# Sharing the low-part split of the plain FFN weight tiles between GpSimd and the Vector engine

A Trainium2 kernel in raw Bass, reviewed for correctness before it was run.

## The reference

~~~python
import jax, jax.numpy as jnp
from jax import lax
import numpy as np
D_MODEL = 1024
BATCH = 1
SEQ = 512
DEPTH = 2
DEC_BATCH = 8
DEC_SEQ = 16
PAST_LEN = 256
CHUNK = 64
N_HEADS = 8
HEAD_DIM = 64
ATT_W = N_HEADS * HEAD_DIM
IDX_HEADS = 4
IDX_DIM = 64
TOPK_MAX = 256
CONV_W = 512
CONV_K = 3
D_FF = 2816
Q_BLOCK = 64
ROPE_THETA = 10000.0
EPS = 1e-6
NEG = -1e30
IDX_SCALE = (IDX_DIM ** -0.5) * (IDX_HEADS ** -0.5)
IN_SIZES = (ATT_W, ATT_W, ATT_W, IDX_HEADS * IDX_DIM, IDX_DIM, IDX_HEADS, CONV_W, CONV_W, CONV_W, 2 * D_MODEL)
W_IN_COLS = sum(IN_SIZES)
kernel_name = 'dsa_shortconv_macaron_stream_step'
def rms_norm(x, g):
    xf = x.astype(jnp.float32)
    y = xf * lax.rsqrt(jnp.mean(xf * xf, axis=-1, keepdims=True) + EPS)
    return (y * g.astype(jnp.float32)).astype(x.dtype)
def half_swiglu(x, g, w_up, w_down):
    h = rms_norm(x, g)
    a, b = jnp.split(h @ w_up, 2, axis=-1)
    return x + 0.5 * ((jax.nn.silu(a) * b) @ w_down)
def rope(x, pos):
    half = x.shape[-1] // 2
    freqs = ROPE_THETA ** (-jnp.arange(half, dtype=jnp.float32) / half)
    ang = pos.astype(jnp.float32)[:, None] * freqs[None, :]
    cos = jnp.cos(ang)[:, None, :]
    sin = jnp.sin(ang)[:, None, :]
    xf = x.astype(jnp.float32)
    x1, x2 = xf[..., :half], xf[..., half:]
    return jnp.concatenate([x1 * cos - x2 * sin, x1 * sin + x2 * cos], axis=-1).astype(x.dtype)
def dsa_attend(q, qi, wi, k_all, v_all, ki_all, q_pos, k_pos, top_k):
    B = q.shape[0]
    s_idx = jnp.einsum('bthd,bsd->bths', qi, ki_all).astype(jnp.float32)
    score = jnp.einsum('bths,bth->bts', jax.nn.relu(s_idx), wi.astype(jnp.float32)) * IDX_SCALE
    q_chunk = q_pos // CHUNK
    k_chunk = k_pos // CHUNK
    adm = k_chunk[None, :] <= q_chunk[:, None]
    score = jnp.where(adm[None], score, NEG)
    _, idx = lax.top_k(score, top_k)
    valid = k_chunk[idx] <= q_chunk[None, :, None]
    bidx = jnp.arange(B)[:, None, None]
    k_sel = k_all[bidx, idx]
    v_sel = v_all[bidx, idx]
    logits = jnp.einsum('bthd,btkhd->bhtk', q, k_sel).astype(jnp.float32) * (HEAD_DIM ** -0.5)
    logits = jnp.where(valid[:, None], logits, NEG)
    p = jax.nn.softmax(logits, axis=-1).astype(v_sel.dtype)
    return jnp.einsum('bhtk,btkhd->bthd', p, v_sel)
def sparse_attention(q, qi, wi, k_all, v_all, ki_all, q_pos, k_pos, top_k):
    B, T = q.shape[0], q.shape[1]
    if T <= Q_BLOCK:
        return dsa_attend(q, qi, wi, k_all, v_all, ki_all, q_pos, k_pos, top_k)
    nb = T // Q_BLOCK
    def blk(a):
        return jnp.moveaxis(a.reshape((B, nb, Q_BLOCK) + a.shape[2:]), 1, 0)
    xs = (blk(q), blk(qi), blk(wi), q_pos.reshape(nb, Q_BLOCK))
    out = lax.map(lambda s: dsa_attend(s[0], s[1], s[2], k_all, v_all, ki_all, s[3], k_pos, top_k), xs)
    return jnp.moveaxis(out, 0, 1).reshape(B, T, N_HEADS, HEAD_DIM)
def split_cols(p):
    offs = []
    acc = 0
    for s in IN_SIZES[:-1]:
        acc += s
        offs.append(acc)
    return jnp.split(p, offs, axis=-1)
def layer(x, pos, k_past, v_past, ki_past, conv_past,
          ffn1_norm, ffn1_up, ffn1_down, mix_norm, w_in, conv_w, w_branch, w_out,
          ffn2_norm, ffn2_up, ffn2_down):
    B, T, _ = x.shape
    x = half_swiglu(x, ffn1_norm, ffn1_up, ffn1_down)
    h = rms_norm(x, mix_norm)
    q, k, v, qi, ki, wi, cb, cc, cx, gates = split_cols(h @ w_in)
    q = rope(q.reshape(B, T, N_HEADS, HEAD_DIM), pos)
    k = rope(k.reshape(B, T, N_HEADS, HEAD_DIM), pos)
    v = v.reshape(B, T, N_HEADS, HEAD_DIM)
    qi = rope(qi.reshape(B, T, IDX_HEADS, IDX_DIM), pos)
    ki = rope(ki[:, :, None, :], pos)[:, :, 0, :]
    u = cc * cx
    if k_past is None:
        k_all, v_all, ki_all = k, v, ki
        k_pos = pos
        conv_prev = jnp.zeros((B, CONV_K - 1, CONV_W), u.dtype)
    else:
        k_all = jnp.concatenate([k_past, k], axis=1)
        v_all = jnp.concatenate([v_past, v], axis=1)
        ki_all = jnp.concatenate([ki_past, ki], axis=1)
        k_pos = jnp.arange(k_all.shape[1])
        conv_prev = conv_past
    top_k = min(TOPK_MAX, k_all.shape[1] // 4)
    o_att = sparse_attention(q, qi, wi, k_all, v_all, ki_all, pos, k_pos, top_k).reshape(B, T, ATT_W)
    u_pad = jnp.concatenate([conv_prev, u], axis=1)
    y_conv = conv_w[0] * u_pad[:, 0:T]
    for j in range(1, CONV_K):
        y_conv = y_conv + conv_w[j] * u_pad[:, j:j + T]
    o_conv = cb * y_conv
    y_a = o_att @ w_branch[:ATT_W]
    y_b = o_conv @ w_branch[ATT_W:]
    g_a, g_b = jnp.split(jax.nn.sigmoid(gates), 2, axis=-1)
    x = x + (g_a * y_a + g_b * y_b) @ w_out
    x = half_swiglu(x, ffn2_norm, ffn2_up, ffn2_down)
    return x, k, v, ki, u_pad[:, -(CONV_K - 1):]
def setup_inputs(seed: int = 0) -> dict:
    key = jax.random.key(seed)
    ks = jax.random.split(key, 20)
    f = jnp.float32
    def w(k, shape, fan_in):
        return jax.random.normal(k, shape, f) * (fan_in ** -0.5)
    def gain(k, shape):
        return 1.0 + 0.01 * jax.random.normal(k, shape, f)
    return {
        'x_prompt': jax.random.normal(ks[0], (BATCH, SEQ, D_MODEL), f),
        'x_sample': jax.random.normal(ks[1], (DEC_BATCH, DEC_SEQ, D_MODEL), f),
        'cache_k': jax.random.normal(ks[2], (DEPTH, DEC_BATCH, PAST_LEN, N_HEADS, HEAD_DIM), f),
        'cache_v': jax.random.normal(ks[3], (DEPTH, DEC_BATCH, PAST_LEN, N_HEADS, HEAD_DIM), f),
        'cache_kidx': jax.random.normal(ks[4], (DEPTH, DEC_BATCH, PAST_LEN, IDX_DIM), f),
        'state_conv': jax.random.normal(ks[5], (DEPTH, DEC_BATCH, CONV_K - 1, CONV_W), f),
        'ffn1_norm': gain(ks[6], (DEPTH, D_MODEL)),
        'ffn1_up': w(ks[7], (DEPTH, D_MODEL, 2 * D_FF), D_MODEL),
        'ffn1_down': w(ks[8], (DEPTH, D_FF, D_MODEL), D_FF),
        'mix_norm': gain(ks[9], (DEPTH, D_MODEL)),
        'w_in': w(ks[10], (DEPTH, D_MODEL, W_IN_COLS), D_MODEL),
        'conv_w': w(ks[11], (DEPTH, CONV_K, CONV_W), CONV_K),
        'w_branch': w(ks[12], (DEPTH, ATT_W + CONV_W, D_MODEL), ATT_W),
        'w_out': w(ks[13], (DEPTH, D_MODEL, D_MODEL), D_MODEL),
        'ffn2_norm': gain(ks[14], (DEPTH, D_MODEL)),
        'ffn2_up': w(ks[15], (DEPTH, D_MODEL, 2 * D_FF), D_MODEL),
        'ffn2_down': w(ks[16], (DEPTH, D_FF, D_MODEL), D_FF),
        'final_norm': gain(ks[17], (D_MODEL,)),
    }
def reference(x_prompt, x_sample, cache_k, cache_v, cache_kidx, state_conv,
              ffn1_norm, ffn1_up, ffn1_down, mix_norm, w_in, conv_w, w_branch, w_out,
              ffn2_norm, ffn2_up, ffn2_down, final_norm):
    pos_p = jnp.arange(x_prompt.shape[1])
    pos_s = cache_k.shape[2] + jnp.arange(x_sample.shape[1])
    xp, xs = x_prompt, x_sample
    kp, vp, kip, cp = [], [], [], []
    kss, vss, kis, cs = [], [], [], []
    for i in range(DEPTH):
        wts = (ffn1_norm[i], ffn1_up[i], ffn1_down[i], mix_norm[i], w_in[i], conv_w[i],
               w_branch[i], w_out[i], ffn2_norm[i], ffn2_up[i], ffn2_down[i])
        xp, k1, v1, ki1, c1 = layer(xp, pos_p, None, None, None, None, *wts)
        xs, k2, v2, ki2, c2 = layer(xs, pos_s, cache_k[i], cache_v[i], cache_kidx[i], state_conv[i], *wts)
        kp.append(k1); vp.append(v1); kip.append(ki1); cp.append(c1)
        kss.append(k2); vss.append(v2); kis.append(ki2); cs.append(c2)
    y_prompt = rms_norm(xp, final_norm)
    y_sample = rms_norm(xs, final_norm)
    return (y_prompt, y_sample,
            jnp.stack(kp), jnp.stack(vp), jnp.stack(kip), jnp.stack(cp),
            jnp.stack(kss), jnp.stack(vss), jnp.stack(kis), jnp.stack(cs))
_drawn_inputs = setup_inputs
def setup_inputs(seed=0):
    import zlib
    import numpy as np
    out = dict(_drawn_inputs(seed))
    spreads = {}
    factors = {'ffn1_norm': 4.025,
     'ffn2_norm': 51.784,
     'final_norm': 188.797,
     'mix_norm': 3.648,
     'cache_k': 3.185,
     'cache_v': 4.357}
    for name, (base, spread) in spreads.items():
        noise = np.random.default_rng([zlib.crc32(name.encode()), seed]).standard_normal(out[name].shape)
        drawn = base * np.exp(spread * noise) if base else spread * noise
        out[name] = __import__('jax').numpy.asarray(drawn.astype(out[name].dtype))
    for name, factor in factors.items():
        out[name] = (out[name] * factor).astype(out[name].dtype)
    return out
~~~

## The kernel before

This version passed the check below.

Parts that the change does not touch are left out, as marked.

~~~python
from contextlib import ExitStack
import numpy as np
import concourse.bass as bass
from concourse import mybir
D_MODEL, SEQ, DEPTH, STREAMS, NEW, PAST = 1024, 512, 2, 8, 16, 256
HEADS, HD, ATT_W = 8, 64, 512
IDX_HEADS, CONV_W, D_FF = 4, 512, 2816
EPS = 1e-6
TOP_PROMPT = min(256, SEQ // 4)
TOP_STREAM = min(256, (PAST + NEW) // 4)
P = 128
T = SEQ + STREAMS * NEW
KEYS = PAST + NEW
HALF = T // 2
KB = D_MODEL // P
TT = T // P
FB = D_FF // P
GROUPS = [6, 6, 6, 4]
AB = ATT_W // P
CB = CONV_W // P
PLAIN = 3
DVE_JOBS = 4
SPLIT_GROUPS = 3
HIDDEN = list(range(6)) + [6 * g + i for g in range(1, SPLIT_GROUPS) for i in (0, 3, 1, 4, 2, 5)] + list(range(6 * SPLIT_GROUPS, FB))
JOBS = [("up", p) for p in range(PLAIN, 7)] + [("down", d) for d in range(KB // 2)]
# ... lines 26 to 28 left out
NJ = len(JOBS)
UPS, DOWNS = FB - PLAIN, SPLIT_GROUPS * KB // 2
assert NJ % 2 and UPS + DOWNS == NJ
LAST = GROUPS[SPLIT_GROUPS]
LAST_AT = FB - LAST
GROUP_AT = [sum(2 * n + KB for n in GROUPS[:g]) for g in range(len(GROUPS) + 1)]
WAITING = tuple(6 * g for g in range(1, SPLIT_GROUPS + 1))
# ... lines 36 to 57 left out
FFN_WEIGHTS = 2 * FB + KB * len(GROUPS)
FFN_TILES = 2 * PLAIN + KB
FFN_RES = 2 * PLAIN + KB
Q_AT, V_AT = 3, 3 + 2 * AB + 1
PROJ = V_AT + KB // 2 + 3 * CB
PROJ_RES = 3 + 2 * AB + 1 + 3 * CB
MIX_TILES = PROJ + 3 * KB + KB
FFN1_AT, MIX_AT, FFN2_AT = 0, FFN_TILES, FFN_TILES + MIX_TILES
GATE_AT = MIX_AT + PROJ
OUT_AT = GATE_AT + 3 * KB
WEIGHTS = 2 * FFN_WEIGHTS + MIX_TILES
TILES = 2 * FFN_TILES + MIX_TILES
MIX_RES, GATE_RES = FFN_RES, FFN_RES + PROJ_RES
OUT_RES, FFN2_RES = GATE_RES + 2 * KB, GATE_RES + 3 * KB
RESULTS = FFN2_RES + FFN_RES
ALL_TILES = DEPTH * WEIGHTS
NEG = -1e30
TAKEN = -3.0e38
MASK = -float(2 ** 100)
IDX_UNITS = [(t, h) for t in (3, 2, 1) for h in range(IDX_HEADS)] + [(4, h) for h in range(IDX_HEADS)]
IDX_COLS = {1: 2 * P, 2: 3 * P, 3: 4 * P, 4: PAST + P}
SLOTS = IDX_COLS[4] + (-TOP_STREAM) % 8
ROUNDS = {1: TOP_PROMPT // 8, 2: TOP_PROMPT // 8, 3: TOP_PROMPT // 8, 4: (TOP_STREAM + 7) // 8}
NROUNDS = max(ROUNDS.values())
ATT_UNITS, ITEMS = [], []
# ... lines 83 to 88 left out
NU, NI, PAIRS = len(ATT_UNITS), len(ITEMS), HEADS // 2
ITEM_OF = [i for i, units in enumerate(ITEMS) for _ in units]
PROMPT_BEFORE = [sum(k == "prompt" for k, _, _ in ATT_UNITS[:u]) for u in range(NU)]
CONV_AT, CONV_RES = GATE_AT - 3 * CB, GATE_RES - 3 * CB
assert GATE_AT % 2 == FFN_TILES % 2 == PLAIN * 2 % 2 == TILES % 2 == RESULTS % 2 == MIX_AT % 2 == MIX_RES % 2 == CONV_AT % 2 == CONV_RES % 2 == 0
EARLY_CONV = 6
HALF_TILES = (Q_AT, Q_AT + 1)
UNITS_AFTER = [0, 0, 0, 1, 1, 2, 2, 2]
SPREAD_AFTER = 1
BOTH_TILES = 5
SUM_BEFORE = 5
PART = T // 4
BEFORE_V = 5
LATE_CONV = 3 * CB - EARLY_CONV
ACT_SQUARES = 5
Y_PARTS = [(0, 0, 2), (0, 2, 4)] + [(_j, 0, 4) for _j in range(1, KB - 1)] + [(KB - 1, 0, 2), (KB - 1, 2, 4)]
SUM_ORDER = ((0, 1, 5), (2, 6, 3, 7, 4))
WARM_UP = 3
DOUBLE = 30
PIECES = [[] for _ in range(NU + 3)]
# ... lines 109 to 112 left out
LATE_DEAL = {_t: ((2, 4 if _t == 2 else 3), (4, 5), 5) if _t < 4 else ((1, 2), (3, 4), 3) for _t in range(LATE_CONV)}
LATE_DONE = {_s: _t for _s in range(NU + 3) for _t, _c in PIECES[_s] if _c == KB - 1}
F = mybir.dt.float32
R = mybir.dt.float32r
B16 = mybir.dt.bfloat16
ALU = mybir.AluOpType
ACT = mybir.ActivationFunctionType
AX = mybir.AxisListType.X
def build(nc, wts, x_in, gains_in, cos_in, sin_in, ident_in, bmask_in, convw_in, state_in,
          kcache_in, vcache_in, kidx_in, y_out, k_out, v_out, ki_out, conv_out):
    ctx = ExitStack()
    with ctx:
# ... lines 125 to 216 left out
        G_AT = {"T1": 0, "T3": 1, "T2": 2, "T4": 3}
# ... lines 218 to 244 left out
        lin = [ctx.enter_context(nc.psum_tensor(f"lin{i}", [P, 2, 512], F)) for i in range(2)]
        bank = ctx.enter_context(nc.psum_tensor("bank", [P, 4, 512], F))
# ... lines 247 to 261 left out
        class Signal:
            def __init__(self, name, per_layer, ahead=0):
                self.sem = ctx.enter_context(nc.semaphore(name))
# ... lines 265 to 267 left out
        raw_in = [ctx.enter_context(nc.semaphore(f"raw_in{i}")) for i in range(2)]
        consts_in = ctx.enter_context(nc.semaphore("consts_in"))
        gains_landed = ctx.enter_context(nc.semaphore("gains_landed"))
        x_landed = [ctx.enter_context(nc.semaphore(f"x_landed{j}")) for j in range(KB)]
# ... lines 272 to 308 left out
        first_squares = ctx.enter_context(nc.semaphore("first_squares"))
        more_squares = ctx.enter_context(nc.semaphore("more_squares"))
        gain_in_place = ctx.enter_context(nc.semaphore("gain_in_place"))
# ... lines 312 to 382 left out
        half_left = ctx.enter_context(nc.semaphore("half_left"))
        half_squared = ctx.enter_context(nc.semaphore("half_squared"))
        y_scaled = ctx.enter_context(nc.semaphore("y_scaled"))
        y_stored = ctx.enter_context(nc.semaphore("y_stored"))
        ident_in_place = ctx.enter_context(nc.semaphore("ident_in_place"))
        ones_set = ctx.enter_context(nc.semaphore("ones_set"))
# ... lines 389 to 408 left out
        NCONST = 2
        @block.sync
        def _(sp):
            for j in range(KB):
                if j in (0, 2):
                    s = j // 2
                    sp.dma_start(w_raw[:, s, :], wts[s]).then_inc(raw_in[s], 16)
                sp.dma_start(x[:, j, :], x_in[:, j, :]).then_inc(x_landed[j], 16)
            for dst, src in ((ident[:, :], ident_in), (bmask_f[:, :], bmask_in)):
                sp.dma_start(dst, src).then_inc(consts_in, 16)
            def load(L, n, weight, after_odd=None, cols=KB * P):
                if after_odd is None:
                    sp.wait_ge(lo_ready.sem, lo_ready.count(L, n - 1))
                else:
                    pair_free(L, after_odd)
                sp.dma_start(w_raw[:, n % 2, 0:cols], wts[L * WEIGHTS + weight][:, 0:cols]).then_inc(raw_in[n % 2], 16)
            def pair_free(L, q):
                sp.wait_ge(strip_ready["S3"].sem, strip_ready["S3"].count(L, q + 1))
# ... lines 427 to 438 left out
            load_job(0, 0, 0)
            def load_ffn(L, f, n0, w0):
                for n in range(2, 2 * PLAIN):
                    load(L, n0 + n, w0 + n)
                q, n1 = f * NJ, n0 + 2 * PLAIN
                for k in range(1, NJ):
                    if k == 1:
                        sp.wait_ge(lo_ready.sem, lo_ready.count(L, n1))
                    load_job(L, q + k, w0)
                for j in range(KB):
# ... lines 449 to 465 left out
        def _(pool):
            def low(L, k, i=0, half=None, tokens=None, alone=False, all_cols=KB * P):
                cols = slice(0, all_cols) if half is None else slice(half * KB * P // 2, (half + 1) * KB * P // 2)
                pool.wait_ge(hi_ready.sem, hi_ready.count(L, k + 1) + 2 * i)
                if tokens:
                    pool.wait_ge(h_ready.sem, h_ready.count(L, tokens - KB))
# ... lines 472 to 474 left out
                if half != 0 or alone:
                    ins.then_inc(lo_ready.sem, 1)
            def normalise(L, u):
                n = unit_columns(u)
                pool.wait_ge(inv_done.sem, inv_done.count(L, u + 1))
                p_ = probs[u % 3][:, 0:n]
                nc.gpsimd.tensor_tensor(p_, p_, inv[:, u % 3:u % 3 + 1].to_broadcast([P, n]),
                                        ALU.mult).then_inc(prob_done.sem, 1)
            def weigh_past(L, ct):
                st, sc, first = state[:, ct, :, :], past[:, ct, :, :], past[:, CB, :, 0:1]
                w = [convw[:, ct, i:i + 1].unsqueeze(2).to_broadcast([P, STREAMS, 2 - i]) for i in range(2)]
                if ct == 0:
                    pool.wait_ge(layer_in.sem, layer_in.count(L, 48))
                    pool.wait_ge(idx_products.sem, idx_products.count(L, len(IDX_UNITS)))
                else:
                    pool.wait_ge(conv_past.sem, conv_past.count(L, 4 * ct))
                nc.gpsimd.tensor_tensor(sc, st, w[0], ALU.mult).then_inc(conv_past.sem, 1)
                nc.gpsimd.tensor_tensor(first, st[:, :, 1:2], w[1], ALU.mult).then_inc(conv_past.sem, 1)
                pool.wait_ge(conv_past.sem, conv_past.count(L, 4 * ct + 2))
                nc.gpsimd.tensor_tensor(sc[:, :, 0:1], sc[:, :, 0:1], first, ALU.add).then_inc(conv_past.sem, 2)
            def convolve(L, ct, part_=None):
                u0, u1, y = tmp[:, 1, :], tap1[:, :], tmp[:, 2, :]
                u0s, u1s, ys = [z[:, SEQ:T].rearrange("p (b t) -> p b t", t=NEW) for z in (u0, u1, y)]
                pool.wait_ge(conv_scaled.sem, conv_scaled.count(L, ct + 1))
                steps = [(y[:, 1:SEQ], u1[:, 0:SEQ - 1], 0), (ys[:, :, 1:NEW], u1s[:, :, 0:NEW - 1], 0),
                         (y[:, 2:SEQ], u0[:, 0:SEQ - 2], 1), (ys[:, :, 2:NEW], u0s[:, :, 0:NEW - 2], 2),
                         (ys[:, :, 0:2], past[:, ct, :, :], 4)]
                for out, src, after in {None: steps, 0: steps[:2], 1: steps[2:]}[part_]:
                    if after:
                        pool.wait_ge(conv_step.sem, conv_step.count(L, 5 * ct + after))
                    if after == 4:
                        pool.wait_ge(conv_past.sem, conv_past.count(L, 4 * ct + 4))
                    nc.gpsimd.tensor_tensor(out, out, src, ALU.add).then_inc(conv_step.sem, 1)
            def gate_conv(L, ct):
                pool.wait_ge(conv_step.sem, conv_step.count(L, 5 * ct + 5))
                pool.wait_ge(evacuated.sem, evacuated.count(L, CONV_RES + 3 * ct + 3))
                nc.gpsimd.tensor_tensor(tmp[:, 2, :], tmp[:, 0, :], tmp[:, 2, :], ALU.mult).then_inc(conv_gated.sem, 1)
            def low_strip(L, q, name):
                block_ = {"A11": 0, "A12": 1, "A22": 3}[name]
                k = job(q)[1]
                cols = slice(0, width(k))
                pool.wait_ge(strip_hi_done[name].sem, strip_hi_done[name].count(L, q + 1))
                nc.gpsimd.tensor_tensor(strip_lo[name][:, cols], raw_pair[k % 2][:, block_, cols],
                                        strip_hi[name][:, cols].bitcast(F), ALU.subtract).then_inc(strip_ready[name].sem, 1)
            def ffn(L, f, n0):
                n, q = n0 + 2 * PLAIN, f * NJ
                for k in range(n0, n):
                    low(L, k, tokens=(2, KB)[k] if L == f == 0 and k < 2 else None)
                for k in range(NJ):
                    if DVE_JOBS <= k + 1 < NJ:
                        low_strip(L, q + k + 1, "A11")
                    if k >= DVE_JOBS:
                        low_strip(L, q + k, "A22")
                    if DVE_JOBS <= k + 1 < NJ:
                        low_strip(L, q + k + 1, "A12")
                for k in range(KB):
                    low(L, n + k, all_cols=LAST * P)
            for L in range(DEPTH):
                ffn(L, 0, FFN1_AT)
                for k in range(Q_AT + 3):
                    if k in HALF_TILES:
                        low(L, MIX_AT + k, half=0, alone=True)
                    else:
                        low(L, MIX_AT + k)
                with pool.Fori(0, (CONV_AT - MIX_AT - Q_AT - 3) // 2) as i:
                    for k in range(2):
                        low(L, MIX_AT + Q_AT + 3 + k, i)
                for k in range(3):
                    low(L, CONV_AT + k)
                weigh_past(L, 0)
                low(L, CONV_AT + 3)
                convolve(L, 0)
                low(L, CONV_AT + 4)
                gate_conv(L, 0)
                low(L, CONV_AT + 5)
                weigh_past(L, 1)
                low(L, CONV_AT + 6)
                convolve(L, 1, part_=0)
                for step in range(NU + 8):
                    if 1 <= step <= NU and ATT_UNITS[step - 1][0] == "prompt":
                        normalise(L, step - 1)
                    if step == 2:
                        convolve(L, 1, part_=1)
                    if step in (3, 4):
                        low(L, CONV_AT + EARLY_CONV + 1, half=step - 3)
                    if step == 7:
                        gate_conv(L, 1)
                    if step == 8:
                        weigh_past(L, 2)
                    for ago in range(1, 7):
                        if step - ago not in LATE_DONE:
                            continue
# ... lines 567 to 585 left out
        def _(pe):
# ... lines 587 to 593 left out
            def linear(L, n, m, s, hi, lo, blocks=KB, before_last=None, out=None, after_block=None, frees_rows=False):
                out = res(s) if out is None else out
                pe.wait_ge(evacuated.sem, evacuated.count(L, m - 1))
                pe.wait_ge(lo_ready.sem, lo_ready.count(L, n + 1))
                for c in range(blocks):
                    if before_last and c == blocks - 1:
# ... lines 600 to 606 left out
            def first_linear(L, n, m, p):
                s = n % 2
                pe.wait_ge(evacuated.sem, evacuated.count(L, m - 1))
                pe.wait_ge(lo_ready.sem, lo_ready.count(L, n + 1))
                for c in range(KB):
                    if c == SUM_BEFORE:
# ... lines 613 to 616 left out
            def value_tile(L, j):
                n = MIX_AT + V_AT + j
                pe.wait_ge(lo_ready.sem, lo_ready.count(L, n + 1))
                for c in range(2):
                    w = [z[:, n % 2, c * ATT_W:(c + 1) * ATT_W] for z in (w_hi, w_lo)]
# ... lines 622 to 656 left out
            def opening_pair():
# ... lines 658 to 662 left out
                for c in range(KB):
                    pe.wait_ge(h_hi_done.sem, h_hi_done.count(0, c + 1 - KB))
                    if c == 0:
                        pe.wait_ge(hi_ready.sem, hi_ready.count(0, 1))
                    half_products(0, w_hi, h_hi, c, first=c == 0)
                    if 2 <= c < BOTH_TILES:
# ... lines 669 to 673 left out
                    if c == 1:
                        pe.wait_ge(hi_ready.sem, hi_ready.count(0, 2))
                        for b in range(2):
                            half_products(1, w_hi, h_hi, b, first=b == 0)
# ... lines 678 to 680 left out
                for s in range(2):
                    for c in range(BOTH_TILES, KB) if s else ():
                        half_products(s, w_hi, h_hi, c)
                        half_products(s, w_hi, h_lo, c)
                    pe.wait_ge(lo_ready.sem, lo_ready.count(0, s + 1))
                    for c in range(KB):
                        ins = half_products(s, w_lo, h_hi, c, last=c == KB - 1)
# ... lines 688 to 802 left out
            def jobs(L, f, q, m):
# ... lines 804 to 814 left out
                m3(L, q + NJ - 1)
            def ffn(L, f, n0, m0):
                q = f * NJ
                if L == f == 0:
# ... lines 819 to 826 left out
                with pe.Fori(0, KB // 2) as i:
                    pe.wait_ge(g_ready.sem, g_ready.count(L, f * FB + FB - 2))
                    for s in range(2):
                        pe.wait_ge(evacuated.sem, evacuated.count(L, m0 + s - 1 + 2 * i))
                        pe.wait_ge(lo_ready.sem, lo_ready.count(L, n0 + s + 1 + 2 * i))
                        for c in range(LAST):
                            if s == 0 and c >= LAST - 2:
# ... lines 834 to 935 left out
            for L in range(DEPTH):
# ... lines 937 to 954 left out
                for part_ in range(2):
                    pe.wait_ge(lo_ready.sem, lo_ready.count(L, n + 1))
                    for c in range(KB // 2):
                        b = KB // 2 * part_ + c
# ... lines 959 to 991 left out
                for step in range(NU + 3):
# ... lines 993 to 998 left out
                    def piece(tile, c):
                        n, m = CONV_AT + EARLY_CONV + tile, CONV_RES + EARLY_CONV + tile
                        if c == 0:
                            pe.wait_ge(evacuated.sem, evacuated.count(L, m if tile else m - 1))
                            pe.wait_ge(lo_ready.sem, lo_ready.count(L, n + 1))
                        ins = passes(res(0), n % 2, c, h_hi[:, c, :], h_lo[:, c, :], c == 0, c == KB - 1)
                        if c == KB - 1:
# ... lines 1006 to 1015 left out
                with pe.Fori(0, KB // 2) as jj:
                    pe.wait_ge(evacuated.sem, evacuated.count(L, GATE_RES))
                    for j2 in range(2):
                        for s in range(2):
# ... lines 1020 to 1022 left out
                            ring = (3 * j2 + s) % 2
                            pe.wait_ge(lo_ready.sem, lo_ready.count(L, GATE_AT + 1 + 3 * j2 + s + 6 * jj))
                            for c in range(KB):
                                ins = passes(res(s), ring, c, h_hi[:, c, :], h_lo[:, c, :], c == 0, c == KB - 1)
                            ins.then_inc(tile_done.sem, 1)
                        ring = (3 * j2 + 2) % 2
                        pe.wait_ge(o_att_lo.sem, o_att_lo.count(L, AB))
                        pe.wait_ge(lo_ready.sem, lo_ready.count(L, GATE_AT + 3 + 3 * j2 + 6 * jj))
                        pe.wait_ge(mixed.sem, mixed.count(L, 3 * j2 + 6 * jj))
                        for part_ in range(2):
# ... lines 1033 to 1048 left out
        def _(act):
            def split(L, k, i=0, step=2, cols=KB * P):
                s = k % 2
                act.wait_ge(tile_done.sem, L * TILES + (k - 1) + (step * i))
                act.wait_ge(raw_in[s], L * (8 * TILES) + 16 * (k // 2 + 1) + (8 * step) * i)
                nc.scalar.activation(w_hi[:, s, 0:cols], w_raw[:, s, 0:cols], ACT.Copy).then_inc(hi_ready.sem, 1)
            def norm_block(L, p, j):
                if (L, p) != (DEPTH - 1, 3):
# ... lines 1057 to 1066 left out
            def root(L, p):
                act.wait_ge(mean_done.sem, mean_done.count(L, p))
                nc.scalar.activation(root_, mean, ACT.Sqrt).then_inc(root_done.sem, 1)
            def closing(L, n0, m0, p, next_q=None, cols=KB * P):
                for j in range(KB):
                    more = (L, p) != (DEPTH - 1, 3) or j + 2 < KB
# ... lines 1073 to 1351 left out
            def first_split(s):
                act.wait_ge(raw_in[s], 16)
                nc.scalar.activation(w_hi[:, s, :], w_raw[:, s, :], ACT.Copy).then_inc(hi_ready.sem, 1)
            def first_hi(j):
                act.wait_ge(x_landed[j], 16)
# ... lines 1357 to 1530 left out
        def _(dve):
# ... lines 1532 to 1542 left out
            def lo_block(L, p, j):
                dve.wait_ge(h_hi_done.sem, h_hi_done.count(L, (p - 1) * KB + j + 1))
                nc.vector.scalar_tensor_tensor(out=h_lo[:, j, :], in0=x[:, j, :], scalar=gain[:, j:j + 1],
                                               in1=h_hi[:, j, :].bitcast(F), op0=ALU.mult,
                                               op1=ALU.subtract).then_inc(h_ready.sem, 1)
            def norm_block(L, p, j):
                if (L, p) == (DEPTH - 1, 3):
# ... lines 1550 to 1570 left out
            def take_r(L, p):
                dve.wait_ge(spread_done.sem, spread_done.count(L, p))
                nc.vector.tensor_copy(quarters(r[:, :]), spread_out).then_inc(r_ready.sem, 1)
            def closing(L, n0, m0, p, factor, next_q=None):
                arm(3 * L + p)
                dve.wait_ge(armed.sem, armed.count(L, p))
                for j in range(KB):
                    dve.wait_ge(tile_done.sem, tile_done.count(L, n0 + j + 1))
                    if (L, p, j) == (DEPTH - 1, 3, KB - 1):
                        for half, signal in enumerate((half_left, evacuated.sem)):
# ... lines 1581 to 1623 left out
            def lo_strip(L, q, name):
# ... lines 1625 to 1630 left out
                nc.vector.tensor_tensor(strip_lo[name][:, cols], src, strip_hi[name][:, cols].bitcast(F),
                                        ALU.subtract).then_inc(strip_ready[name].sem, 1)
            def add_m1(L, f, q):
                dve.wait_ge(first_m1_kept.sem, first_m1_kept.count(L, f + 1))
# ... lines 1635 to 1691 left out
            def lo_first_half(L, f, p, early, late):
                c = half_block(p)[2]
                nc.vector.tensor_tensor(g_sums[c][:, G_AT["T1"], :], late, early, ALU.subtract)
                dve.wait_ge(g_hi_done.sem, g_hi_done.count(L, f * FB + p + 1))
                nc.vector.tensor_tensor(b11_lo[c], early, b11_hi[c].bitcast(F), ALU.subtract).then_inc(g_ready.sem, 1)
            def add_second_half(L, q):
                f, k = job(q)
# ... lines 1699 to 1704 left out
                dve.wait_ge(g_ready.sem, g_ready.count(L, f * FB + first + 1))
                nc.vector.tensor_tensor(t2, late, t1, ALU.subtract).then_inc(g_summed.sem, 1)
                nc.vector.tensor_tensor(t3, late, t3, ALU.subtract)
                dve.wait_ge(g_summed.sem, g_summed.count(L, 2 * n + 1))
                nc.vector.tensor_tensor(t4, early, t2, ALU.subtract).then_inc(g_summed.sem, 1)
            def lo_pair(L, q):
                f, k = job(q)
# ... lines 1712 to 1714 left out
                nc.vector.tensor_tensor(pair_lo[c], halves(tmp[:, 0, :]), pair_hi[c].bitcast(F),
                                        ALU.subtract).then_inc(g_ready.sem, 1)
            def lo_g_sums(L, q):
                f, k = job(q)
# ... lines 1719 to 1721 left out
                nc.vector.tensor_tensor(g_sums_lo[c][:, :, :], g_sums[c][:, :, :], g_sums_hi[c][:, :, :].bitcast(F),
                                        ALU.subtract).then_inc(g_sums_ready.sem, 1)
            def second_half(k):
                return is_up(k) and JOBS[k][1] < LAST_AT and half_block(JOBS[k][1])[1] == 1
            def lo_g(L, q):
# ... lines 1727 to 1729 left out
                if p >= LAST_AT:
                    slot = p - LAST_AT
                    dve.wait_ge(g_hi_done.sem, g_hi_done.count(L, f * FB + p + 1))
                    nc.vector.tensor_tensor(last_lo[slot], src, last_hi[slot].bitcast(F), ALU.subtract).then_inc(g_ready.sem, 1)
                elif second_half(k):
                    lo_pair(L, q)
# ... lines 1736 to 1740 left out
            def lo_tokens(L, f, k):
# ... lines 1742 to 1744 left out
                nc.vector.tensor_tensor(h_lo[at_], h_scaled[rows][:, :, cols], h_hi[at_].bitcast(F),
                                        ALU.subtract).then_inc(B_ready.sem, 1)
            def first_fourth(L, q):
                dve.wait_ge(sums_done["S2"].sem, sums_done["S2"].count(L, q + 1))
                nc.vector.tensor_tensor(S4_sum[:, :], raw_pair[0][:, 1, :], S2_sum(0),
                                        ALU.subtract).then_inc(sums_done["S4"].sem, 1)
            def first_fourth_lo(L, q):
                dve.wait_ge(strip_hi_done["S4"].sem, strip_hi_done["S4"].count(L, q + 1))
                nc.vector.tensor_tensor(strip_lo["S4"][:, :], S4_sum[:, :], strip_hi["S4"][:, :].bitcast(F),
                                        ALU.subtract).then_inc(strip_ready["S4"].sem, 1)
            def lo_last(L, f):
                dve.wait_ge(last_made.sem, last_made.count(L, f + 1))
                lo_first_half(L, f, PLAIN - 1, last_a[:, 0:HALF], last_a[:, HALF:T])
            def first_job(L, f, q, n):
# ... lines 1759 to 1782 left out
                lo_strip(L, q + 1, "S3")
                dve.wait_ge(silu_done.sem, silu_done.count(L, (f + 1) * PLAIN))
                nc.vector.tensor_tensor(last_a[:, :], last_a[:, :], last_b[:, :], ALU.mult).then_inc(last_made.sem, 1)
                lo_strip(L, q + 1, "S1")
# ... lines 1787 to 1802 left out
            def jobs(L, f, q, n):
# ... lines 1804 to 1844 left out
                    if second_half(k - 2) and is_up(k):
                        lo_g_sums(L, q + k - 2)
                    if opens_next and k == 3:
                        lo_g_sums(L, q + k - 1)
                    if more and not opens_next and k != 2:
                        lo_strip(L, q + k + 1, "S3")
                    if is_up(k - 1) and not waiting(k - 1):
                        lo_g(L, q + k - 1)
                    if opens_next:
                        if k != 3:
                            lo_g_sums(L, q + k - 1)
                        lo_strip(L, q + k + 1, "S3")
                    if is_up(k) and not is_up(k - 1):
                        lo_g(L, q + k - 1 - KB // 2)
                    if not is_up(k):
                        x_u_two(L, q + k)
                e = q + NJ - 1
                c22(L, e)
                gate_early(L, e)
                c12(L, e)
                gate_late(L, e)
                lo_g(L, e)
            def scale_tokens(L, f, c):
                nc.vector.scalar_tensor_tensor(out=quarters(h_scaled[c // 4][:, c % 4, :]), in0=quarters(x[:, c, :]),
                                               scalar=gain[:, c:c + 1], in1=spread_out, op0=ALU.mult,
                                               op1=ALU.mult).then_inc(h_scaled_done.sem, 1)
            def add_tokens(L, f, name):
                one, two = h_scaled[0], h_scaled[1]
                early, late = slice(0, HALF), slice(HALF, T)
                k = ("T1", "T2", "T3", "T4").index(name)
                if k == 0:
                    dve.wait_ge(h_scaled_done.sem, h_scaled_done.count(L, KB * (f + 1)))
                if name == "T2":
                    dve.wait_ge(T_summed.sem, T_summed.count(L, 4 * f + 1))
                if name == "T4":
                    dve.wait_ge(T_summed.sem, T_summed.count(L, 4 * f + 2))
                a, b = {"T1": (one[:, :, late], one[:, :, early]), "T3": (two[:, :, late], one[:, :, late]),
                        "T2": (two[:, :, late], T_sum["T1"][:, :, :]),
                        "T4": (two[:, :, early], T_sum["T2"][:, :, :])}[name]
                nc.vector.tensor_tensor(T_sum[name][:, :, :], a, b, ALU.subtract).then_inc(T_summed.sem, 1)
            def lo_sums(L, f, name):
                k = ("T1", "T2", "T3", "T4").index(name)
                dve.wait_ge(T_hi_done.sem, T_hi_done.count(L, 4 * f + k + 1))
                nc.vector.tensor_tensor(T_lo[name][:, :, :], T_sum[name][:, :, :], T_hi[name][:, :, :].bitcast(F),
                                        ALU.subtract).then_inc(T_ready.sem, 1)
            def ffn(L, f, n0, m0):
                q = f * NJ
                take_r(L, (0, 2)[f])
                dve.wait_ge(r_ready.sem, r_ready.count(L, (0, 2)[f]))
                nc.vector.memset(waited[:, 0:1], 0.0)
                if L == f == 0:
                    add_strips(L, q, "S2")
                for k in range(PLAIN - 1):
                    leave(L, n0 + 2 * k, m0, 0, tmp[:, 0, :], r[:, :])
                    if k == 0:
                        for c in range(4):
                            scale_tokens(L, f, c)
                    if k == 1:
                        add_tokens(L, f, "T1")
                        add_tokens(L, f, "T2")
                    dve.wait_ge(silu_done.sem, silu_done.count(L, f * PLAIN + k + 1))
                    nc.vector.tensor_tensor(quarters(tmp[:, 1, :]), quarters(tmp[:, 1, :]), spread_out,
                                            ALU.mult).then_inc(silu_scaled.sem, 1)
                    dve.wait_ge(silu_scaled.sem, silu_scaled.count(L, f * (PLAIN - 1) + k + 1))
                    leave(L, n0 + 2 * k + 1, m0, 1, tmp[:, 2, :], tmp[:, 1, :])
                    if k == 0:
                        for c in range(4, 8):
                            scale_tokens(L, f, c)
                    if k == 1:
                        add_tokens(L, f, "T3")
                        add_tokens(L, f, "T4")
                    dve.wait_ge(evacuated.sem, evacuated.count(L, m0 + 2 * k + 2))
                    lo_first_half(L, f, k, tmp[:, 2, 0:HALF], tmp[:, 2, HALF:T])
                    if k == 1:
                        if L == f == 0:
                            add_strips(L, q, "S3")
                            first_fourth(L, q)
                        lo_sums(L, f, "T2")
                        lo_sums(L, f, "T1")
                        if L == f == 0:
                            lo_strip(L, q, "S1")
                n0, m0 = n0 + 2 * PLAIN, m0 + 2 * PLAIN
                jobs(L, f, q, n0)
                closing(L, n0, m0, (1, 3)[f], 0.5, (L + 1, 0) if f and L < DEPTH - 1 else None)
            def scores_of(t):
                if t == 4:
                    return s_scores[:, 0:PAST + P]
                start = {1: 0, 2: 2 * P, 3: 5 * P}[t]
                return scores[:, start:start + IDX_COLS[t]]
            def add_head(L, u):
                t, h = IDX_UNITS[u]
                dve.wait_ge(relu_done.sem, relu_done.count(L, u + 1))
                part_ = prob[:, u % 2, 0:IDX_COLS[t]]
                weight = wi[:, t, h:h + 1]
                if h == 0:
                    ins = nc.vector.tensor_scalar(scores_of(t), part_, weight, 0.0, ALU.mult, ALU.add)
                else:
                    dve.wait_ge(idx_added.sem, idx_added.count(L, u))
                    ins = nc.vector.scalar_tensor_tensor(out=scores_of(t), in0=part_, scalar=weight,
                                                         in1=scores_of(t), op0=ALU.mult, op1=ALU.add)
                ins.then_inc(idx_added.sem, 1)
            def in_round(k):
                return [(t, s_scores[:, :] if t == 4 else scores_of(t)) for t in (3, 2, 1, 4) if k < ROUNDS[t]]
            def find_top(L, k):
                if k:
                    dve.wait_ge(top_taken.sem, top_taken.count(L, k))
                else:
                    dve.wait_ge(scores_ready.sem, scores_ready.count(L, 1))
                nc.vector.memset(waited[:, 0:1], 0.0)
                for t, left in in_round(k):
                    ins = nc.vector.max(top8[:, t - 1, :], left)
                ins.then_inc(top_found.sem, 1)
            def take_top(L, k):
                dve.wait_ge(top_found.sem, top_found.count(L, k + 1))
                nc.vector.memset(waited[:, 0:1], 0.0)
                for t, left in in_round(k):
# ... lines 1961 to 2042 left out
            def pT_lo(L, u):
# ... lines 2044 to 2046 left out
                nc.vector.tensor_tensor(pT[a][:, 0:nb, 1, h % 2, :],
                                        turn_banks[u % 2][:, 0:nb * P].rearrange("p (c q) -> p c q", q=P),
                                        pT[a][:, 0:nb, 0, h % 2, :].bitcast(F), ALU.subtract).then_inc(pT_split.sem, 1)
            def lo_k(L, pair):
                dve.wait_ge(kq_hi.sem, kq_hi.count(L, pair + 1))
                nc.vector.tensor_tensor(k_lo[:, pair, 0:SEQ], kT[:, pair, 0:SEQ], k_hi[pair % 2][:, :].bitcast(F),
                                        ALU.subtract)
            def lo_q(L, pair):
                dve.wait_ge(kq_hi.sem, kq_hi.count(L, pair + 1))
                nc.vector.tensor_tensor(q_lo[:, pair, 0:SEQ], qT[:, pair, 0:SEQ], q_hi[pair % 2][:, :].bitcast(F),
                                        ALU.subtract).then_inc(kq_split.sem, 1)
            def lo_v(L, pair):
                cols = slice(pair * P, (pair + 1) * P)
                dve.wait_ge(v_hi_done.sem, v_hi_done.count(L, pair + 1))
                nc.vector.tensor_tensor(v_lo[:, 0:4, cols], v_sb[:, 0:4, cols], v_hi[pair % 2][:, :, :].bitcast(F),
                                        ALU.subtract).then_inc(v_split.sem, 1)
            nc.vector.memset(ones[:, :], 1.0).then_inc(evacuated.sem, 1)
            nc.vector.memset(pick[:, :], 0.0).then_inc(evacuated.sem, 1)
# ... lines 2065 to 2085 left out
            for L in range(DEPTH):
# ... lines 2087 to 2121 left out
                nc.vector.tensor_tensor(ki_lo[:, :], kiT[:, :], ki_hi[:, :].bitcast(F),
                                        ALU.subtract).then_inc(idx_split.sem, 1)
                def take_wi():
                    dve.wait_ge(turned_wi.sem, turned_wi.count(L, 1))
# ... lines 2126 to 2187 left out
                def conv_lo(ct):
                    dve.wait_ge(o_conv_hi.sem, o_conv_hi.count(L, ct + 1))
                    nc.vector.tensor_tensor(g_lo[:, AB + ct, :], tmp[:, 2, :], g_hi[:, AB + ct, :].bitcast(F),
                                            ALU.subtract).then_inc(o_conv_lo.sem, 1)
                for tile in range(EARLY_CONV):
                    if tile == EARLY_CONV - 1:
# ... lines 2194 to 2232 left out
                for c in range(AB):
                    dve.wait_ge(o_att_hi.sem, o_att_hi.count(L, c + 1))
                    nc.vector.tensor_tensor(g_lo[:, c, :], qT[:, c, :], g_hi[:, c, :].bitcast(F),
                                            ALU.subtract).then_inc(o_att_lo.sem, 1)
                with dve.Fori(0, KB // 2) as jj:
                    for j2 in range(2):
# ... lines 2239 to 2249 left out
                        nc.vector.tensor_tensor(m_lo[:, 2 * jj + j2, :], tmp[:, 2, :],
                                                m_hi[:, 2 * jj + j2, :].bitcast(F), ALU.subtract).then_inc(m_ready.sem, 1)
                closing(L, OUT_AT, OUT_RES, 2, 1.0, (L, NJ))
                ffn(L, 1, FFN2_AT, FFN2_RES)
# ... lines 2254 to 2263 left out
def kernel(x_prompt, x_sample, cache_k, cache_v, cache_kidx, state_conv, ffn1_norm, ffn1_up, ffn1_down,
# ... lines 2265 to 2326 left out
    pos = np.concatenate([np.arange(SEQ), np.tile(PAST + np.arange(NEW), STREAMS)]).astype(f32)
    angle = (pos[None, :] * freqs[:, None]).astype(f32).astype(np.float64)
    cos = np.tile(np.cos(angle), (4, 1)).astype(f32)
    sin = np.tile(np.concatenate([-np.sin(angle), np.sin(angle)]), (2, 1)).astype(f32)
# ... lines 2331 to 2352 left out
    for name, v_ in arrays.items():
        maps[name] = np.ascontiguousarray(v_)
        args.append(nc.dram_tensor(name, v_.shape, F, kind="ExternalInput").ap())
    for name, shape in outs.items():
        args.append(nc.dram_tensor(name, shape, F, kind="ExternalOutput").ap())
# ... lines 2358 to 2371 left out
~~~

## The change

Each FFN opens with six plain weight tiles, and each tile needs a low part, `w_raw - w_hi`, before the TensorEngine can run its three-pass product. GpSimd computed all six. The change leaves it the first three and gives tiles `n0 + 3` to `n0 + 5` to the Vector engine through a new `lo_weights`, placed between token-scaling and token-sum steps. The aim is to shorten the wait for low parts at the start of every FFN, since a two-input subtract is faster on the Vector engine.

~~~diff
--- before.py
+++ after.py
@@ -517,9 +517,9 @@
                 nc.gpsimd.tensor_tensor(strip_lo[name][:, cols], raw_pair[k % 2][:, block_, cols],
                                         strip_hi[name][:, cols].bitcast(F), ALU.subtract).then_inc(strip_ready[name].sem, 1)
             def ffn(L, f, n0):
                 n, q = n0 + 2 * PLAIN, f * NJ
-                for k in range(n0, n):
+                for k in range(n0, n0 + PLAIN):
                     low(L, k, tokens=(2, KB)[k] if L == f == 0 and k < 2 else None)
                 for k in range(NJ):
                     if DVE_JOBS <= k + 1 < NJ:
                         low_strip(L, q + k + 1, "A11")
@@ -1886,8 +1886,13 @@
                 k = ("T1", "T2", "T3", "T4").index(name)
                 dve.wait_ge(T_hi_done.sem, T_hi_done.count(L, 4 * f + k + 1))
                 nc.vector.tensor_tensor(T_lo[name][:, :, :], T_sum[name][:, :, :], T_hi[name][:, :, :].bitcast(F),
                                         ALU.subtract).then_inc(T_ready.sem, 1)
+            def lo_weights(L, n):
+                s = n % 2
+                dve.wait_ge(hi_ready.sem, hi_ready.count(L, n + 1))
+                nc.vector.tensor_tensor(w_lo[:, s, :], w_raw[:, s, :], w_hi[:, s, :].bitcast(F),
+                                        ALU.subtract).then_inc(lo_ready.sem, 1)
             def ffn(L, f, n0, m0):
                 q = f * NJ
                 take_r(L, (0, 2)[f])
                 dve.wait_ge(r_ready.sem, r_ready.count(L, (0, 2)[f]))
@@ -1900,19 +1905,24 @@
                         for c in range(4):
                             scale_tokens(L, f, c)
                     if k == 1:
                         add_tokens(L, f, "T1")
+                        lo_weights(L, n0 + 4)
                         add_tokens(L, f, "T2")
                     dve.wait_ge(silu_done.sem, silu_done.count(L, f * PLAIN + k + 1))
                     nc.vector.tensor_tensor(quarters(tmp[:, 1, :]), quarters(tmp[:, 1, :]), spread_out,
                                             ALU.mult).then_inc(silu_scaled.sem, 1)
                     dve.wait_ge(silu_scaled.sem, silu_scaled.count(L, f * (PLAIN - 1) + k + 1))
                     leave(L, n0 + 2 * k + 1, m0, 1, tmp[:, 2, :], tmp[:, 1, :])
                     if k == 0:
-                        for c in range(4, 8):
+                        for c in range(4, 6):
+                            scale_tokens(L, f, c)
+                        lo_weights(L, n0 + 3)
+                        for c in range(6, 8):
                             scale_tokens(L, f, c)
                     if k == 1:
                         add_tokens(L, f, "T3")
+                        lo_weights(L, n0 + 5)
                         add_tokens(L, f, "T4")
                     dve.wait_ge(evacuated.sem, evacuated.count(L, m0 + 2 * k + 2))
                     lo_first_half(L, f, k, tmp[:, 2, 0:HALF], tmp[:, 2, HALF:T])
                     if k == 1:
~~~

## The check

The check is the build for the chip, then a run in the instruction-level simulator with its race detector on. The run must end, and the outputs must be finite and agree with the reference within bounds. The ways it can end:

A. it passes
B. a data race: two accesses to the same memory (SBUF, PSUM or DRAM) that nothing orders, a PSUM bank conflict among them
C. a semaphore race: a wait that different increments can meet, or an increment or clear that is not ordered with a wait and can change what the wait sees
D. deadlock or hang: instructions wait on each other for ever, whether the build finds the cycle, the simulator stops, or the run times out
E. NaN or inf turns up in an output or on the way
F. wrong values: finite, but they differ from the reference by more than the check allows
G. a read of memory that was never written or still holds another tile's data, or an access out of bounds
H. the build refuses the kernel: no space, an operand or instruction that the hardware rules do not allow, or a check of the builder such as low-precision accumulation
I. the chip stops the program with an error

## The review, before the run

Numbers below are for L = 0, f = 0, where `n0` is 0. The other FFNs are shifted copies.

**`lo_ready`, who increments it.** Every increment shown in the old code came from GpSimd's `low`, so a count of n + 1 named tile n. GpSimd now gives increments 1 to 3 (tiles 0 to 2) and DVE gives 4 to 6 (tiles 3 to 5). The total per FFN is still 6 + KB, so later counts stay right. The open question is whether DVE's first increment is ordered after GpSimd's third.

**What precedes GpSimd's `low(2)`.** It needs `hi_ready` ≥ 3, and GpSimd's own program order.

**What precedes DVE's `lo_weights(3)`.**
- `hi_ready.count(L, n + 1)` is ≥ 4, so ACT has run `split(3)`.
- `split(3)` waits `tile_done` ≥ 2, which means tile 1 is finished, and waits the raw load of tile 3.
- That load waits `lo_ready.count(L, n - 1)`, which is ≥ 2, so the low part of tile 1 is finished.
- In DVE's own order, `leave(L, n0 + 1, ...)` consumes tile 1.

None of these needs `low(2)`. The ring has two slots: tile 3 uses slot 1 and tile 2 uses slot 0, so freeing slot 1 says nothing of slot 0. An ACT wait on tile 2 placed before `split(3)` would close the gap. ACT's order is not shown, but such a wait would hold tile 3's weights back until tile 2 is done, which defeats the double buffer.

**Which waits can be met wrongly.** PE's tile 2 waits `lo_ready.count(L, n + 1)`, which is 3. SP's load of tile 4 into slot 0 also waits 3. Values 1 and 2 are fixed. The third increment may come from GpSimd's `low(2)` or from DVE's `lo_weights(3)`. In the second case PE could read `w_lo` slot 0 before it is written, and the DMA could overwrite `w_raw` slot 0 while GpSimd reads it.

**Timing.** By the Trainium skill's GPSIMD reference, a two-input GpSimd op costs about 2.6 cycles per element, about 2.2 µs for 1024 columns. `split(3)` waits for the whole of tile 1's matmuls after tile 2's split could start. The usual order is therefore right and values would probably agree, but no semaphore states that order.

**Contrast.** `strip_ready` is also shared between DVE and GpSimd. `strip_hi[name]` has no ring index, so the next high part has to wait for PE's use of the previous strip, which orders the increments. The weight ring has no such link.

**Later increments.** `lo_weights(4)` follows `leave` of tile 2, and `lo_weights(5)` follows `leave` of tile 3. DVE increments in its own order. GpSimd's next `low`, for tile 6, follows loads behind SP's `lo_ready.count(L, n1)`, so that hand-back is ordered.

**Slots.** `w_lo[:, s, :]` is free because `split(k)` waits for tile k - 2. `w_raw` and `w_hi` are read after `hi_ready`. Safe apart from the ambiguity above.

**Deadlock.** `lo_weights(3)` sits after `leave` of tile 1, which `split(3)` needs at most through `tile_done`. `lo_weights(4)` and `(5)` follow the `leave` of the tile two before them. A hang would need ACT to place a later silu or `T_hi` before these splits, which is unlikely.

**Operands and numerics.** The shape is [128, 1024], `w_hi` is bitcast to F, the op is the same subtract, and all operands are in SBUF on all partitions. Nothing is unwritten. Tile 3's subtract does not overlap the `h_scaled` writes around it in the code shown.

**Least trust:** `lo_weights(L, n0 + 3)` in the `k == 0` branch. It increments a counting semaphore with no order against GpSimd's increment for `n0 + 2`. Placed after `leave(L, n0 + 2, ...)` it would be ordered, and so would a separate semaphore for DVE's tiles.

A 0.24, B 0.08, C 0.58, D 0.05, E 0.01, F 0.01, G 0.01, H 0.01, I 0.01

Forecast: C

## The result

The version failed with a semaphore race.

~~~text
SemaphoreRace: DVE (I-26746) increments semaphore 113:lo_ready from 3 to 4 and is not ordered after SP (I-194)'s wait for it >= 3, which can be met by Pool (I-1165) (incremented it to 3) and also by this update: on hardware the wait may pass after either.
~~~

## The repair

A later version passed the same check. Against the failing version:

~~~diff
--- before.py
+++ after.py
@@ -1883,18 +1883,19 @@
                         "T4": (two[:, :, early], T_sum["T2"][:, :, :])}[name]
                 nc.vector.tensor_tensor(T_sum[name][:, :, :], a, b, ALU.subtract).then_inc(T_summed.sem, 1)
             def lo_sums(L, f, name):
                 k = ("T1", "T2", "T3", "T4").index(name)
                 dve.wait_ge(T_hi_done.sem, T_hi_done.count(L, 4 * f + k + 1))
                 nc.vector.tensor_tensor(T_lo[name][:, :, :], T_sum[name][:, :, :], T_hi[name][:, :, :].bitcast(F),
                                         ALU.subtract).then_inc(T_ready.sem, 1)
             def lo_weights(L, n):
                 s = n % 2
+                dve.wait_ge(lo_ready.sem, lo_ready.count(L, n))
                 dve.wait_ge(hi_ready.sem, hi_ready.count(L, n + 1))
                 nc.vector.tensor_tensor(w_lo[:, s, :], w_raw[:, s, :], w_hi[:, s, :].bitcast(F),
                                         ALU.subtract).then_inc(lo_ready.sem, 1)
             def ffn(L, f, n0, m0):
                 q = f * NJ
                 take_r(L, (0, 2)[f])
                 dve.wait_ge(r_ready.sem, r_ready.count(L, (0, 2)[f]))
                 nc.vector.memset(waited[:, 0:1], 0.0)
                 if L == f == 0:
~~~

## Why

**The fault.** `lo_ready` is one counting semaphore, and its waits use its value as a tile number. Before the change, GpSimd's `low` made the low parts of all six plain tiles in program order. The change cuts GpSimd's loop to `for k in range(n0, n0 + PLAIN):` and lets `lo_weights` on DVE add the next three increments. Nothing orders DVE's first increment after GpSimd's third.

**Counting it out for the first FFN, `n0` = 0.**
- GpSimd's `low` for tiles 0, 1 and 2 should bring the semaphore to 1, 2 and 3.
- DVE's `lo_weights(L, n0 + 3)` should bring it to 4.
- SP's loop `for n in range(2, 2 * PLAIN):` waits `lo_ready.count(L, n - 1)`. For tiles 2, 3 and 4 that is 1, 2 and 3. The wait for 3 guards the load of tile 4 into `w_raw` slot 0, which tile 2 occupies.

The tool's message fits these numbers. Pool took the semaphore to 3, DVE took it from 3 to 4, and SP waits for 3. In the simulated run the increments came in the intended order. The complaint is that DVE's update could equally have been the third.

**Why nothing orders them.** `lo_weights(L, n0 + 3)` waits only `hi_ready.count(L, n + 1)`, which is 4. ACT's fourth split waits for the raw load of tile 3 and for `tile_done` of 2. The load of tile 3 needs `lo_ready` of 2, so the first two increments are pinned to GpSimd. Tile 3 lives in slot 1, so none of these waits needs GpSimd's low part of tile 2 in slot 0.

**What a swapped order would release.** If DVE made the third increment, SP could start loading tile 4 over `w_raw` slot 0 while GpSimd still reads tile 2 there. PE's wait for tile 2, `lo_ready.count(L, n + 1)`, is also 3. It could pass with `w_lo` slot 0 still holding tile 0's low part. The message names only SP's wait.

**The repair.** One line does it: `dve.wait_ge(lo_ready.sem, lo_ready.count(L, n))` at the head of `lo_weights`. For tile 3 it waits for 3. Only the three GpSimd increments can give that value, since DVE's own increment for the tile comes after the wait. DVE's increment for tile 3 can therefore only be the step from 3 to 4, and in this FFN a wait for 3 implies that the low part of tile 2 is written.

This is a cure, because it adds the missing order and leaves the buffers and other counts alone. For tiles 4 and 5 the same line waits for 4 and 5, values that DVE's own earlier increments supply, so there it adds no order between the two engines. The rest of the diff is context. The repaired version passed the same check, so the new wait closed no cycle there.

**Another possible cure.** Moving the first `lo_weights` call after `leave` of tile 2 should also order it, since PE cannot finish tile 2 before GpSimd's third increment. Not run.

**What is not settled.** `Signal`'s body and ACT's order are left out. That the reported wait guards tile 4 rests on the value 3 and the load loop. The later FFNs use the same calls, but the message is about one place only. Whether PE's wait would have been reported next is not shown.

## On a chip

It could do harm: if DVE's increment came before GpSimd's third, tile 4 could land in `w_raw` under GpSimd's read, or PE could use a stale low part, giving finite but wrong values. This rests on the code; the Trainium skill's SBUF page adds that a GpSimd instruction reading SBUF can be fully blocked by a DVE instruction with two SBUF inputs, so GpSimd's timing is no guarantee. No run shown had the order reversed.

## The review in hindsight

The review was right, and the deciding step was to list what must precede `lo_weights(3)` and find that "None of these needs `low(2)`." It named SP's load of tile 4 and its wait for 3, which fits the wait in the message, and expected the usual order to be the intended one, as the run showed. Its proposed cure by placement differs from the repair's added wait.

One flaw lies in the timing paragraph. It says "`split(3)` waits for the whole of tile 1's matmuls after tile 2's split could start", while its numbers are for L = 0, f = 0. There `opening_pair` issues some of tile 1's products among tile 0's, as `half_products(1, w_hi, h_hi, b, first=b == 0)` under `if c == 1:` shows. The margin is therefore smaller than stated in the first FFN. The forecast did not rest on it.

## What to carry to other kernels

When work behind one counting semaphore is divided between two engines, check that each engine's first increment after a hand-over is ordered after the other's last one. A correct total is not enough, because a wait for a middle value can be met by either. In a ring of two slots, a chain that frees one slot need not order the other slot's increment. In the repaired version a wait by the second engine for the count it takes over from removed the ambiguity; check that only the first engine's increments can supply that count.
